# A change to a kernel

A Trainium2 kernel in raw Bass. Each change is traced through the code before it is run; then its result is given, and at the end why.

## The inputs

From the reference program:

~~~python
D_MODEL = 1024
BATCH = 1
SEQ = 512
DEPTH = 1
N_META = 16
CHUNK = 64
PAD = CHUNK - N_META
M_HEADS = 4
R_HEADS = 4
HEAD_DIM = D_MODEL // (M_HEADS + R_HEADS)
M_WIDTH = M_HEADS * HEAD_DIM
R_WIDTH = R_HEADS * HEAD_DIM
MIX_WIDTH = M_WIDTH + R_WIDTH
PROJ_WIDTH = 4 * M_WIDTH + 4 * R_WIDTH + 2 * M_HEADS
PEER_HEADS = 8
PEER_KEYS = 128
PEER_EXPERTS = PEER_KEYS * PEER_KEYS
PEER_TOPK = 16
PEER_QDIM = 256
PEER_TOKEN_BLOCK = 256
ROPE_BASE = 10000.0
EPS = 1e-6
kernel_name = "hymba_mlstm_retnet_peer_block"
F32 = jnp.float32
_drawn_inputs = setup_inputs
def setup_inputs(seed: int = 0) -> dict:
    key = jax.random.key(seed)
    ks = jax.random.split(key, 16)
    nrm = jax.random.normal
    x = nrm(ks[0], (BATCH, SEQ, D_MODEL), F32)
    meta_tokens = nrm(ks[1], (N_META, D_MODEL), F32)
    norm1_w = 1.0 + 0.01 * nrm(ks[2], (DEPTH, D_MODEL), F32)
    w_in = nrm(ks[3], (DEPTH, D_MODEL, PROJ_WIDTH), F32) * D_MODEL ** -0.5
    i_bias = 0.1 * nrm(ks[4], (DEPTH, M_HEADS), F32)
    f_bias = jnp.linspace(3.0, 6.0, M_HEADS, dtype=F32)[None, :] + 0.01 * nrm(ks[5], (DEPTH, M_HEADS), F32)
    gate_bias = jnp.concatenate([i_bias, f_bias], axis=-1)
    m_norm_w = 1.0 + 0.01 * nrm(ks[6], (DEPTH, M_WIDTH), F32)
    r_norm_w = 1.0 + 0.01 * nrm(ks[7], (DEPTH, R_WIDTH), F32)
    w_out = nrm(ks[8], (DEPTH, MIX_WIDTH, D_MODEL), F32) * MIX_WIDTH ** -0.5
    norm2_w = 1.0 + 0.01 * nrm(ks[9], (DEPTH, D_MODEL), F32)
    peer_w_query = nrm(ks[10], (DEPTH, D_MODEL, PEER_HEADS * PEER_QDIM), F32) * D_MODEL ** -0.5
    peer_sub_keys = nrm(ks[11], (DEPTH, 2, PEER_KEYS, PEER_QDIM // 2), F32) * (PEER_QDIM // 2) ** -0.5
    peer_w_down = nrm(ks[12], (DEPTH, PEER_EXPERTS, D_MODEL), F32) * D_MODEL ** -0.5
    peer_w_up = nrm(ks[13], (DEPTH, PEER_EXPERTS, D_MODEL), F32) * PEER_HEADS ** -0.5
    final_norm_w = 1.0 + 0.01 * nrm(ks[14], (D_MODEL,), F32)
    return {"x": x, "meta_tokens": meta_tokens, "norm1_w": norm1_w, "w_in": w_in,
            "gate_bias": gate_bias, "m_norm_w": m_norm_w, "r_norm_w": r_norm_w, "w_out": w_out,
            "norm2_w": norm2_w, "peer_w_query": peer_w_query, "peer_sub_keys": peer_sub_keys,
            "peer_w_down": peer_w_down, "peer_w_up": peer_w_up, "final_norm_w": final_norm_w}
def setup_inputs(seed=0):
    import zlib
    import numpy as np
    out = dict(_drawn_inputs(seed))
    spreads = {}
    factors = {'m_norm_w': 23.843, 'r_norm_w': 41.726, 'norm2_w': 21.29, 'final_norm_w': 33.123}
    for name, (base, spread) in spreads.items():
        noise = np.random.default_rng([zlib.crc32(name.encode()), seed]).standard_normal(out[name].shape)
        drawn = base * np.exp(spread * noise) if base else spread * noise
        out[name] = __import__('jax').numpy.asarray(drawn.astype(out[name].dtype))
    for name, factor in factors.items():
        out[name] = (out[name] * factor).astype(out[name].dtype)
    return out
~~~

## The kernel

This version passes the check below. Parts that the changes do not touch are left out, as marked.

~~~python
import math
from contextlib import ExitStack
import concourse.bass as bass
from concourse import mybir
F32 = mybir.dt.float32
F32R = mybir.dt.float32r
F16 = mybir.dt.float16
U32 = mybir.dt.uint32
ALU = mybir.AluOpType
ACT = mybir.ActivationFunctionType
AX = mybir.AxisListType
P = 128
D = 1024
KD = D // P
SEQ = 512
META = 16
TOK = SEQ + META
TT = SEQ // P
MH, RH = 4, 4
NH = MH + RH
PH = 8
TOPK = 16
EPS = 1e-6
# ... lines 24 to 29 stand in the diff
B_END = B_UP + P
RING = 4
LEAD = 2
PRE = 4
PLAIN = 12
BUILD = 16
POST = P - PRE - TT * (PLAIN + BUILD)
# ... lines 37 to 42 stand in the diff
T_COS, T_SIN, T_DEC = 0, TOK, 2 * TOK
T_SWAP = T_DEC + RH * TOK
T_ONE = T_SWAP + P
# ... lines 46 to 48 left out
def mixer_peer_kernel(nc, x, meta, w_blocks, w_gates, gate_bias, gains, final_gain, keys, ident_in, table_in, out):
    a_dram = nc.dram_tensor("act_scratch", (P, P, SEQ), F32, kind="Internal").ap()
    g_dram = nc.dram_tensor("gate_scratch", (P, P, SEQ), F32, kind="Internal").ap()
    ctx = ExitStack()
    with ctx:
        def sb(name, shape, dt=F32, scope=ctx):
            return scope.enter_context(nc.sbuf_tensor(name, shape, dt))
        def sem(name):
            return ctx.enter_context(nc.semaphore(name))
        raw = sb("raw", [P, RING, D])
        w_h = sb("w_h", [P, RING, D], F32R)
        w_l = sb("w_l", [P, RING, D], F32R)
        xt_h = sb("xt_h", [P, KD, TOK], F32R)
        xt_l = sb("xt_l", [P, KD, TOK], F32R)
        acc = sb("acc", [P, TT, D])
        ident = sb("ident", [P, P])
# ... lines 65 to 67 left out
        rstd = sb("rstd", [P, 16])
        fence_cell = sb("fence_cell", [P, 5])
        with ExitStack() as region:
            xn = sb("xn", [P, 2, D], scope=region)
            ntmp = sb("ntmp", [P, 2, KD, P], scope=region)
            junk = sb("junk", [P, D], scope=region)
# ... lines 74 to 85 left out
            route = sb("route", [P, 3, PH * TOPK], scope=region)
# ... lines 87 to 90 left out
        y_h = sb("y_h", [P, KD, SEQ], F32R)
        y_l = sb("y_l", [P, KD, SEQ], F32R)
        with ExitStack() as region:
# ... lines 94 to 96 left out
            vT = sb("vT", [P, TOK], scope=region)
# ... lines 98 to 101 left out
            decay = sb("decay", [P, S_WIDTH], scope=region)
# ... lines 103 to 108 left out
            hy = sb("hy", [P, SEQ], scope=region)
            q_raw = sb("q_raw", [P, SEQ], scope=region)
            k_raw = sb("k_raw", [P, TOK], scope=region)
# ... lines 112 to 127 stand in the diff
            a_out = sb("a_out", [P, 2, SEQ], scope=region)
            iota16 = sb("iota16", [P, P], F16, scope=region)
            gate_h = sb("gate_h", [P, P], scope=region)
# ... lines 131 to 137 left out
        ps = ctx.enter_context(nc.psum_tensor("ps", [P, 8, 512], F32))
        w_loaded = [sem(f"w_loaded{i}") for i in range(RING)]
        w_hi, w_lo, w_used = sem("w_hi"), sem("w_lo"), sem("w_used")
        x_loaded = [sem(f"x_loaded{i}") for i in range(TT + 1)]
        c_loaded = sem("c_loaded")
        t_loaded = sem("t_loaded")
        nt_r, nt_xn, nt_tr, nt_f, nt_hi, nt_lo = (sem(n) for n in ("nt_r", "nt_xn", "nt_tr", "nt_f", "nt_hi", "nt_lo"))
        act_own, dve_own = sem("act_own"), sem("dve_own")
        wg_split_h, wg_split = sem("wg_split_h"), sem("wg_split")
        g_mm, g_an, g_ln, g_u, g_ut, g_ready = (sem(n) for n in ("g_mm", "g_an", "g_ln", "g_u", "g_ut", "g_ready"))
        pj_ev, s_done, p_done, pv_done, den_abs = (sem(n) for n in ("pj_ev", "s_done", "p_done", "pv_done", "den_abs"))
# ... lines 149 to 155 stand in the diff
            sem(n) for n in ("chunk_free", "dist_ready", "exp_ready", "route_ready", "route_tr", "oh_ready", "gm_done", "g_ev"))
        a_ready = sem("a_ready")
# ... lines 158 to 167 stand in the diff
                return v if isinstance(v, int) else sp.snap(v)
            def load_weights(q, u):
# ... lines 170 to 174 left out
                if isinstance(q, int):
                    src = w_blocks[b, :, :]
                else:
                    src = w_blocks[bass.ds(b, 1), :, :].rearrange("o p n -> p (o n)")
# ... lines 179 to 264 left out
        def _(pool):
# ... lines 266 to 270 left out
            for h in range(NH + 1):
                for s in range(4):
# ... lines 273 to 275 left out
                    if s == 0 and 1 <= h <= MH:
                        pool.wait_ge(d_done, h)
                        for j in range(TT):
                            blk = decay[:, S_AT[j]:S_AT[j] + P]
# ... lines 280 to 291 stand in the diff
                for u in range(RING):
                    split_low(q, u)
        @block.scalar
        def _(act):
            own = [0]
            def link(ins):
                own[0] += 1
                ins.then_inc(act_own, 1)
                act.wait_ge(act_own, own[0])
            def split_high(q, u, first=False):
                act.wait_ge(w_loaded[u], q * 16 + 16)
                if not first:
                    act.wait_ge(w_used, q * RING + (u - RING + 1))
                nc.scalar.copy(w_h[:, u, :], raw[:, u, :]).then_inc(w_hi, 1)
            def high(b):
                split_high(b // RING, b % RING, first=b < RING)
            def inv_rms(src, n, scratch, ready, rows=P):
                link(nc.scalar.activation(scratch, src, ACT.Square, accum_out=sums[0:rows, n:n + 1]))
                link(nc.scalar.activation(sums[0:rows, n:n + 1], sums[0:rows, n:n + 1], ACT.Ln, bias=EPS, scale=1.0 / D))
                nc.scalar.activation(rstd[0:rows, n:n + 1], sums[0:rows, n:n + 1], ACT.Exp, scale=-0.5).then_inc(ready, 1)
            def high_xt(n):
# ... lines 313 to 320 stand in the diff
                src = acc[:, n, :] if n < TT else mt[:, :]
                rows = P if n < TT else META
                inv_rms(src, n, junk[0:rows, :], nt_r, rows)
                if n == TT:
                    act.wait_ge(c_loaded, 64)
                    nc.scalar.copy(wg_h[:, :], wg[:, :]).then_inc(wg_split_h, 1)
# ... lines 327 to 338 left out
            for h in range(NH + 1):
# ... lines 340 to 343 left out
                if h >= 1:
# ... lines 345 to 350 left out
                    if g < MH:
# ... lines 352 to 359 left out
                        nc.scalar.activation(decay[0:META, S_AT[TT]:S_WIDTH], ps[0:META, 5, :], ACT.Exp,
                                             bias=u_col[0:META, TT, g:g + 1], scale=-1.0)
                        nc.scalar.activation(floor[:, :], ps[:, 6, :], ACT.Exp, scale=-1.0).then_inc(d_done, 1)
# ... lines 363 to 368 stand in the diff
                        if h >= 2:
                            act.wait_ge(s_done, h - 1)
                        nc.scalar.copy(qT[:, pair, :], ps[:, 0, :]).then_inc(pj_ev, 1)
                    else:
                        if h > MH:
                            act.wait_ge(rope_done, h - MH)
                        nc.scalar.copy(q_raw[:, :], ps[:, 0, :]).then_inc(pj_ev, 1)
# ... lines 376 to 383 stand in the diff
                    if g < MH:
                        nc.scalar.activation(hden[:, :], ps[:, 3, :], ACT.Abs).then_inc(den_abs, 1)
                    else:
                        nc.scalar.copy(hx[:, :], ps[:, 7, :]).then_inc(x_ready, 1)
# ... lines 388 to 395 stand in the diff
                if h < NH:
                    high(4 * h + 3 + LEAD)
                    act.wait_ge(w_used, 4 * h + 4)
                    if h >= 2:
                        act.wait_ge(y_ready, h - 1)
                    if is_m:
                        nc.scalar.activation(og[:, pair, :], ps[:, 1, :], ACT.Exp, scale=-1.0).then_inc(pj_ev, 1)
                    else:
                        nc.scalar.copy(og[:, pair, :], ps[:, 1, :]).then_inc(pj_ev, 1)
                        act.wait_ge(pj_ev, 4 * h + 4)
                        nc.scalar.activation(eg[:, :], og[:, pair, :], ACT.Exp, scale=-1.0).then_inc(o_exp, 1)
                if h >= 1:
                    act.wait_ge(var_done, h)
                    link(nc.scalar.activation(hsq[:, :], ps[:, 3, :], ACT.Ln, bias=EPS))
# ... lines 410 to 423 stand in the diff
                    act.wait_ge(w_used, i * 2 + (B_QUERY + p + 1))
                    if not first:
                        act.wait_ge(sc_done, i * 2 + (p - 1))
                    nc.scalar.copy(qx[:, p, :], ps[:, p, :]).then_inc(qx_ready, 1)
                for p in range(2):
# ... lines 429 to 431 left out
                    nc.scalar.copy(sc[:, p, :, :], ps[:, 2 + p, :].rearrange("p (t n) -> p t n", t=TT)).then_inc(sc_ev, 1)
# ... lines 433 to 446 left out
            def down_tile(q, u, first=False):
                split_high(q + (B_DOWN // RING + (u + LEAD) // RING), (u + LEAD) % RING)
                gelu(q, u, first)
# ... lines 450 to 481 left out
            def up_tile(q, u):
                split_high(q + (B_UP // RING + (u + LEAD) // RING), (u + LEAD) % RING)
                high_ga(q + (u + LEAD) // RING, (u + LEAD) % RING, first=isinstance(q, int) and q == 0 and u < LEAD)
# ... lines 485 to 496 left out
        def _(dve):
            own = [0]
            def link(ins):
                own[0] += 1
                ins.then_inc(dve_own, 1)
                dve.wait_ge(dve_own, own[0])
            def scale_rows(n):
                src = acc[:, n, :] if n < TT else (mt[:, :] if n == TT else acc[:, n - TT - 1, :])
                rows = META if n == TT else P
# ... lines 506 to 520 stand in the diff
                t = n if n <= TT else n - TT - 1
# ... lines 522 to 528 stand in the diff
                scale_rows(n)
                if n == TT:
                    dve.wait_ge(wg_split_h, 1)
                    nc.vector.tensor_tensor(wg_l[:, :], wg[:, :], wg_h[:, :].bitcast(F32), ALU.subtract).then_inc(wg_split, 1)
# ... lines 533 to 538 left out
            low_xt(TT)
            dve.wait_ge(t_loaded, 32)
# ... lines 541 to 550 stand in the diff
            dve.wait_ge(g_ln, 1)
            link(nc.vector.scalar_tensor_tensor(gl[:, META:TOK], gf[:, META:TOK], 0.0, hxc[0:MH, :], ALU.min, ALU.subtract))
            link(nc.vector.scalar_tensor_tensor(gl[:, 0:META], gf[:, 0:META], 0.0, rot[0:MH, 0:META], ALU.min, ALU.subtract))
            link(nc.vector.tensor_tensor_scan(gs, g1, gl, 0.0, ALU.mult, ALU.add))
            link(nc.vector.tensor_tensor(gu, gi, gs, ALU.subtract))
# ... lines 556 to 563 stand in the diff
                    gp = g % 2
                    if g >= MH:
                        dve.wait_ge(sw_done, g - MH + 1)
                        if g >= 2:
                            dve.wait_ge(s_done, g - 1)
                        cos, sin = table_cols(T_COS, TOK), table_cols(T_SIN, TOK)
                        link(nc.vector.tensor_tensor(rot[:, 0:SEQ], ps[:, 5, :], sin[:, 0:SEQ], ALU.mult))
# ... lines 571 to 577 stand in the diff
                        dve.wait_ge(o_exp, g - MH + 1)
                        link(nc.vector.tensor_scalar(eg[:, :], eg[:, :], 1.0, None, ALU.add))
                        link(nc.vector.reciprocal(eg[:, :], eg[:, :]))
                        link(nc.vector.tensor_tensor(og[:, gp, :], og[:, gp, :], eg[:, :], ALU.mult))
                    if g >= 1:
                        dve.wait_ge(y_hi, g)
                        nc.vector.tensor_tensor(y_l[:, g - 1, :], hy[:, :], y_h[:, g - 1, :].bitcast(F32), ALU.subtract).then_inc(y_lo, 1)
# ... lines 585 to 599 left out
                    if g < MH:
# ... lines 601 to 605 left out
                        nc.vector.tensor_tensor(hx[:, :], ps[:, 7, :], hden[:, :], ALU.mult).then_inc(x_ready, 1)
                    dve.wait_ge(mean_done, g + 1)
                    nc.vector.tensor_tensor(hxc[:, :], hx[:, :], ps[:, 4, :], ALU.subtract).then_inc(xc_ready, 1)
                    dve.wait_ge(rstd_done, g + 1)
                    head_gain = gain[:, 2 * KD + g:2 * KD + g + 1]
                    if g < MH:
                        nc.vector.scalar_tensor_tensor(hy[:, :], hxc[:, :], head_gain, hsq[:, :], ALU.mult, ALU.mult).then_inc(y_ready, 1)
                    else:
                        link(nc.vector.scalar_tensor_tensor(hxc[:, :], hxc[:, :], head_gain, hsq[:, :], ALU.mult, ALU.mult))
# ... lines 615 to 634 stand in the diff
                dve.wait_ge(semaphore, value)
                nc.vector.tensor_copy(fence_cell[:, 1 + cell:2 + cell], fence_cell[:, 0:1])
            class Steps:
                def __init__(self, index, size):
                    self.index, self.size, self.start, self.n = index, size, own[0], 0
                def step(self, ins):
                    self.n += 1
                    ins.then_inc(dve_own, 1)
# ... lines 643 to 676 left out
            with dve.Fori(0, TT) as r:
# ... lines 678 to 737 left out
                for n in range(P // BATCH):
# ... lines 739 to 741 left out
                    for c in range(BATCH):
# ... lines 743 to 746 left out
                        last = nc.vector.tensor_scalar(onehot[:, slot, 2, c, :], iota16[:, :], route_t[:, 1, t:t + 1], gate_l[:, t:t + 1],
# ... lines 748 to 750 left out
            def weigh(q, u, first=False):
                dve.wait_ge(ag_loaded[u], q * 32 + 32)
                if not first:
                    dve.wait_ge(ga_lo, q * RING + (u - 1))
                nc.vector.tensor_tensor(ga[:, u % 2, :], a_in[:, u, :], g_in[:, u, :], ALU.mult).then_inc(ga_done, 1)
                dve.wait_ge(ga_hi, q * RING + (u + 1))
                nc.vector.tensor_tensor(y_l[:, u, :], ga[:, u % 2, :], y_h[:, u, :].bitcast(F32), ALU.subtract).then_inc(ga_lo, 1)
            for u in range(RING):
                weigh(0, u, first=u < 2)
# ... lines 760 to 773 stand in the diff
        @block.tensor
        def _(pe):
            def three(out_ap, stat, mov, first=True, last=True):
                for i, (s_, m_) in enumerate(((stat[0], mov[0]), (stat[0], mov[1]), (stat[1], mov[0]))):
                    ins = nc.tensor.matmul(out_ap, s_, m_, start=first and i == 0, stop=last and i == 2)
                return ins
            def project(u, bank, width=SEQ, cols=slice(0, SEQ), at=0):
                for k in range(KD):
                    ws = (w_h[:, u, k * P:(k + 1) * P], w_l[:, u, k * P:(k + 1) * P])
                    ins = three(ps[:, bank, at:at + width], ws, (xt_h[:, k, cols], xt_l[:, k, cols]), k == 0, k == KD - 1)
                return ins
            def norm_tile(n):
                rows = META if n == TT else P
                pe.wait_ge(nt_xn, n + 1)
# ... lines 788 to 796 stand in the diff
                norm_tile(n)
# ... lines 798 to 809 stand in the diff
                hp = h % 2
                def block_of(s):
                    b = 4 * h + s
                    pe.wait_ge(w_lo, b + 1)
                    if b >= 2:
                        pe.wait_ge(pj_ev, b - 1)
                    return b
# ... lines 817 to 827 stand in the diff
                        pe.wait_ge(rstd_done, g)
                    if g < MH:
                        pe.wait_ge(d_done, g + 1)
                    else:
                        pe.wait_ge(rope_done, g - MH + 1)
                    for j, (bank, at) in enumerate(((3, 0), (4, 0), (6, 0), (4, COLS[1]))):
                        nc.tensor.matmul(ps[:, bank, at:at + COLS[j]], kT[:, gp, j * P:(j + 1) * P], qT[:, gp, j * P:SEQ], start=True, stop=True)
# ... lines 835 to 844 stand in the diff
                        ins = nc.tensor.matmul(ps[:, bank, :], meta_stat, probs[0:META, S_AT[TT]:S_WIDTH], start=True, stop=False)
                        for j in range(TT):
                            ins = nc.tensor.matmul(ps[:, bank, j * P:SEQ], stats[j], probs[:, S_AT[j]:S_AT[j + 1]],
                                                   start=False, stop=j == TT - 1)
                        return ins
                    if g < MH:
                        over_keys(3, table_cols(T_ONE, P, META), [table_cols(T_ONE, P)] * TT)
# ... lines 852 to 866 stand in the diff
                if h < NH:
# ... lines 868 to 873 stand in the diff
                        ins.then_inc(bc_done, 1)
                    else:
                        pe.wait_ge(pj_ev, 4 * h + 3)
# ... lines 877 to 886 stand in the diff
            def add_rows(u, slot, first, last, order=range(TT), before={}):
                for t in order:
                    if t in before:
                        before[t]()
                    cols = slice(t * P, (t + 1) * P)
                    for i, (y_, w_) in enumerate(((y_h, w_h), (y_h, w_l), (y_l, w_h))):
                        for half in range(2):
# ... lines 894 to 913 stand in the diff
                        pe.wait_ge(sc_ev, i * 2 + (p - 1))
                    for t in range(TT):
                        ins = nc.tensor.matmul(ps[:, 2 + p, t * P:(t + 1) * P], qx[:, p, t * P:(t + 1) * P], keys_t[:, p, :],
                                               start=True, stop=True)
                    ins.then_inc(sc_done, 1)
# ... lines 919 to 923 left out
            def down_tile(q, u, first=False, between={}):
                pe.wait_ge(w_lo, q * RING + (B_DOWN + u + 1))
                if not first:
                    pe.wait_ge(a_ready, q * RING + (u - 1))
                for k in range(KD):
                    ws = (w_h[:, u, k * P:(k + 1) * P], w_l[:, u, k * P:(k + 1) * P])
                    ins = three(ps[:, u % 2, :], ws, (xt_h[:, k, 0:SEQ], xt_l[:, k, 0:SEQ]), k == 0, k == KD - 1)
                    if k in between:
                        between[k]()
                ins.then_inc(w_used, 1)
# ... lines 934 to 946 stand in the diff
                        pe.wait_ge(g_ev, r * (P // BATCH) + (n - 1))
                    for c in range(BATCH):
                        for part in (1, 2):
                            ins = nc.tensor.matmul(ps[:, 2 + n % 2, c * P:(c + 1) * P], onehot[:, n % 2, 0, c, :],
                                                   onehot[:, n % 2, part, c, :], start=part == 1, stop=part == 2)
                    ins.then_inc(gm_done, 1)
                for i in range(BUILD // RING):
                    for u in range(RING):
                        n0 = (i * RING + u) * PER_TILE
                        step = KD // PER_TILE
                        between = {step * (k + 1) - 2: (lambda n=n0 + k: gate_batch(n)) for k in range(PER_TILE)}
# ... lines 958 to 962 left out
            def up_tile(q, u, first=False, last=False):
                pe.wait_ge(w_lo, q * RING + (B_UP + u + 1))
                pe.wait_ge(ga_lo, q * RING + (u + 1))
                if first:
                    add_rows(u, u, first, last, order=(1, 2, 3, 0),
                             before={0: lambda: pe.wait_ge(a_ready, P)}).then_inc(w_used, 1)
                else:
                    add_rows(u, u, first, last).then_inc(w_used, 1)
            for u in range(RING):
                up_tile(0, u, first=u == 0)
# ... lines 973 to 980 stand in the diff
    pos = np.concatenate([np.arange(META, META + SEQ), np.arange(META)]).astype(np.float32)
    half = P // 2
    inv = (np.float32(10000.0) ** (-np.arange(half, dtype=np.float32) / np.float32(half))).astype(np.float32)
    ang = (pos[None, :] * inv[:, None]).astype(np.float32)
    cos, sin = np.cos(ang.astype(np.float64)), np.sin(ang.astype(np.float64))
# ... lines 986 to 998 left out
def kernel(x, meta_tokens, norm1_w, w_in, gate_bias, m_norm_w, r_norm_w, w_out, norm2_w,
# ... lines 1000 to 1002 left out
    from concourse.bass_utils import run_bass_kernel_spmd
    def columns(w):
# ... lines 1005 to 1010 stand in the diff
    by_head = np.concatenate([w_in0[:, c:c + P] for c in head_cols], axis=1)
    down = np.asarray(peer_w_down)[0].reshape(P, P, KD, P).transpose(1, 3, 2, 0).reshape(P, P, D)
    up = np.asarray(peer_w_up)[0].reshape(P, P, D).transpose(1, 0, 2)
    arrays = {
        "x": np.asarray(x),
# ... lines 1016 to 1023 stand in the diff
        "keys": np.asarray(peer_sub_keys)[0].transpose(2, 0, 1),
        "ident": np.eye(P, dtype=np.float32),
# ... lines 1026 to 1037 left out
~~~

## The check

Each version is built for the chip and then run in the instruction-level simulator with its race detector on. The run must end, and the outputs must be finite and agree with the reference within bounds. A version can fail by a data race, a semaphore race, a deadlock, NaN or inf, wrong values, a read of memory that it has not written, or a refusal by the build. The simulator fills memory that was never written with NaN and refuses most reads of bytes that still belong to an earlier tile.

## Change 1, to the kernel above

~~~diff
--- before.py
+++ after.py
@@ -24,6 +24,7 @@
 SCALE = P ** -0.5
 GSCALE = 4096.0
 B_OUT = 4 * NH
+B_OUT2 = B_OUT + 4
 B_QUERY = B_OUT + KD
 B_DOWN = B_QUERY + 2 * PH
 B_UP = B_DOWN + P
@@ -37,6 +38,10 @@
 PIECES = 8
 BATCH = 4
 PER_TILE = P // BATCH // BUILD
+FIRST = 272
+REST = TOK - FIRST
+F_ROW = 32
+G_ROWS = F_ROW + MH
 COLS = [SEQ - P * j for j in range(TT)]
 S_AT = [sum(COLS[:j]) for j in range(TT + 1)]
 S_WIDTH = S_AT[TT] + SEQ
@@ -112,16 +117,19 @@
             rot = sb("rot", [P, TOK], scope=region)
             gm = sb("gm", [MH, 2, TOK], scope=region)
             u_col = sb("u_col", [P, TT + 1, MH], scope=region)
-            wg = sb("wg", [P, KD * 2 * MH], scope=region)
-            wg_h = sb("wg_h", [P, KD * 2 * MH], F32R, scope=region)
-            wg_l = sb("wg_l", [P, KD * 2 * MH], F32R, scope=region)
-            gb = sb("gb", [MH, 2], scope=region)
+            wg = sb("wg", [P, KD * G_ROWS], scope=region)
+            wg_h = sb("wg_h", [P, KD * G_ROWS], F32R, scope=region)
+            wg_l = sb("wg_l", [P, KD * G_ROWS], F32R, scope=region)
+            gb = sb("gb", [G_ROWS, 1], scope=region)
         with ExitStack() as region:
             qx = sb("qx", [P, 2, SEQ], scope=region)
             sc = sb("sc", [P, 2, TT, P], scope=region)
             t8v = sb("t8v", [P, TT, 2, TOPK], scope=region)
             t8i = sb("t8i", [P, TT, 2, TOPK], U32, scope=region)
             sc_rest = sb("sc_rest", [P, 2, TT, P], scope=region)
+            xn2 = sb("xn2", [P, 2, D], scope=region)
+            ntmp2 = sb("ntmp2", [P, 2, KD, P], scope=region)
+            junk_n2 = sb("junk_n2", [P, D], scope=region)
         with ExitStack() as region:
             gchunk = sb("gchunk", [P, P, P], scope=region)
             onehot = sb("onehot", [P, 2, 3, BATCH, P], F16, scope=region)
@@ -149,7 +157,7 @@
         x_ready, mean_done, xc_ready, sq_ready, var_done, rstd_done = (sem(n) for n in ("x_ready", "mean_done", "xc_ready", "sq_ready", "var_done", "rstd_done"))
         y_ready, y_hi, y_lo, o_exp = (sem(n) for n in ("y_ready", "y_hi", "y_lo", "o_exp"))
         vt_done, vt_ev, bc_done, d_done, masked, sw_done, rope_done = (sem(n) for n in ("vt_done", "vt_ev", "bc_done", "d_done", "masked", "sw_done", "rope_done"))
-        mix_added = sem("mix_added")
+        rows_done, mix_added = sem("rows_done"), sem("mix_added")
         qx_ready, sc_done, sc_ev, sc_used = (sem(n) for n in ("qx_ready", "sc_done", "sc_ev", "sc_used"))
         iota_ready = sem("iota_ready")
         chunk_free, dist_ready, exp_ready, route_ready, route_tr, oh_ready, gm_done, g_ev = (
@@ -158,10 +166,12 @@
         a_stored = [sem(f"a_stored{i}") for i in range(2)]
         ag_loaded = [sem(f"ag_loaded{i}") for i in range(RING)]
         ga_done, ga_hi, ga_lo = (sem(n) for n in ("ga_done", "ga_hi", "ga_lo"))
-        f_loaded, res_added, f_r, f_done, stored = (sem(n) for n in ("f_loaded", "res_added", "f_r", "f_done", "stored"))
+        up_rows_done, f_loaded, res_added, f_r, f_done, stored = (sem(n) for n in ("up_rows_done", "f_loaded", "res_added", "f_r", "f_done", "stored"))
         block = ctx.enter_context(nc.Block())
         def table_cols(at, n, rows=P):
             return table[0:rows, at:at + n]
+        def norm_bank(n):
+            return 2 * (n % 2) if n <= TT else 2 * (n - TT - 1)
         @block.sync
         def _(sp):
             def known(v):
@@ -280,12 +290,12 @@
                             last = nc.gpsimd.affine_select(out=blk, in_=blk, compare_op=ALU.is_ge, fill=0.0, base=0,
                                                            pattern=[[1, P]], channel_multiplier=-1)
                         last.then_inc(masked, 1)
-            for b in range(B_OUT + LEAD, B_OUT + RING):
+            for b in range(B_OUT + LEAD, B_QUERY):
                 split_low(b // RING, b % RING)
-            pool.wait_ge(w_used, B_OUT + 1)
+            pool.wait_ge(y_lo, NH)
             nc.gpsimd.iota(iota16[:, :], [[1, P]], base=0, channel_multiplier=0,
                            allow_small_or_imprecise_dtypes=True).then_inc(iota_ready, 1)
-            with pool.Fori(B_OUT // RING + 1, B_DOWN // RING) as q:
+            with pool.Fori(B_QUERY // RING, B_DOWN // RING) as q:
                 for u in range(RING):
                     split_low(q, u)
             with pool.Fori(B_DOWN // RING, B_END // RING) as q:
@@ -313,8 +323,9 @@
                 t = n if n <= TT else n - TT - 1
                 cols = slice(t * P, t * P + P) if n != TT else slice(SEQ, TOK)
                 width = P if n != TT else META
+                tmp = ntmp if n <= TT else ntmp2
                 act.wait_ge(nt_f, n + 1)
-                nc.scalar.copy(xt_h[:, :, cols], ntmp[:, n % 2, :, 0:width]).then_inc(nt_hi, 1)
+                nc.scalar.copy(xt_h[:, :, cols], tmp[:, n % 2, :, 0:width]).then_inc(nt_hi, 1)
             nc.scalar.preload_act_table_set("natural_log_exp_and_others")
             for n in range(TT + 1):
                 act.wait_ge(x_loaded[n], 16)
@@ -363,6 +374,9 @@
                     if g >= 1:
                         act.wait_ge(y_ready, g)
                         nc.scalar.copy(y_h[:, g - 1, :], hy[:, :]).then_inc(y_hi, 1)
+                if h == NH:
+                    for b in range(B_OUT + LEAD, B_OUT2):
+                        high(b)
                 if h < NH:
                     act.wait_ge(w_used, 4 * h + 1)
                     if is_m:
@@ -376,8 +390,8 @@
                     high(4 * h + 1 + LEAD)
                     act.wait_ge(w_used, 4 * h + 2)
                     dst = kT[:, pair, :] if is_m else k_raw[:, :]
-                    nc.scalar.copy(dst[:, 0:SEQ], ps[:, 1, :])
-                    nc.scalar.copy(dst[:, SEQ:TOK], ps[:, 2, 0:META]).then_inc(pj_ev, 1)
+                    nc.scalar.copy(dst[:, 0:FIRST], ps[:, 1, 0:FIRST])
+                    nc.scalar.copy(dst[:, FIRST:TOK], ps[:, 2, 0:REST]).then_inc(pj_ev, 1)
                 if h >= 1:
                     g = h - 1
                     act.wait_ge(pv_done, g + 1)
@@ -388,8 +402,8 @@
                 if h < NH:
                     high(4 * h + 2 + LEAD)
                     act.wait_ge(w_used, 4 * h + 3)
-                    nc.scalar.copy(vT[:, 0:SEQ], ps[:, 0, :])
-                    nc.scalar.copy(vT[:, SEQ:TOK], ps[:, 2, META:2 * META]).then_inc(pj_ev, 1)
+                    nc.scalar.copy(vT[:, 0:FIRST], ps[:, 0, 0:FIRST])
+                    nc.scalar.copy(vT[:, FIRST:TOK], ps[:, 2, REST:2 * REST]).then_inc(pj_ev, 1)
                 if h >= 1:
                     act.wait_ge(xc_ready, h)
                     nc.scalar.activation(hsq[:, :], hxc[:, :], ACT.Square).then_inc(sq_ready, 1)
@@ -410,14 +424,16 @@
                     nc.scalar.activation(hsq[:, :], hsq[:, :], ACT.Exp, scale=-0.5).then_inc(rstd_done, 1)
             act.wait_ge(y_ready, NH)
             nc.scalar.copy(y_h[:, NH - 1, :], hy[:, :]).then_inc(y_hi, 1)
-            for j in range(KD):
-                high(B_OUT + j + LEAD)
+            for b in range(B_OUT2, B_QUERY):
+                high(b)
             for n in range(TT + 1, 2 * TT + 1):
                 act.wait_ge(mix_added, n - TT)
-                inv_rms(acc[:, n - TT - 1, :], n, junk[:, :], nt_r)
-                if n >= TT + 3:
-                    high_xt(n - 2)
-            high_xt(2 * TT - 1)
+                inv_rms(acc[:, n - TT - 1, :], n, junk_n2[:, :], nt_r)
+                if n >= TT + 2:
+                    high_xt(n - 1)
+                if n == 2 * TT - 1:
+                    for b in range(B_QUERY, B_QUERY + LEAD):
+                        high(b)
             high_xt(2 * TT)
             def query(i, first=False):
                 for p in range(2):
@@ -506,15 +522,16 @@
                 dve.wait_ge(nt_r, n + 1)
                 if n >= 2:
                     dve.wait_ge(nt_tr, n - 1)
-                nc.vector.tensor_scalar(xn[0:rows, n % 2, :], src, rstd[0:rows, n:n + 1], None, ALU.mult).then_inc(nt_xn, 1)
+                nc.vector.tensor_scalar((xn if n <= TT else xn2)[0:rows, n % 2, :], src, rstd[0:rows, n:n + 1], None, ALU.mult).then_inc(nt_xn, 1)
             def apply_gain(n):
                 width = META if n == TT else P
                 g0 = 0 if n <= TT else KD
                 dve.wait_ge(nt_tr, n + 1)
                 if n >= 2:
                     dve.wait_ge(nt_lo, n - 1)
-                src = ps[:, 2 * (n % 2):2 * (n % 2) + 2, :].rearrange("p b (k c) -> p (b k) c", c=P)
-                nc.vector.tensor_tensor(ntmp[:, n % 2, :, 0:width], src[:, :, 0:width],
+                bank = norm_bank(n)
+                src = ps[:, bank:bank + 2, :].rearrange("p b (k c) -> p (b k) c", c=P)
+                nc.vector.tensor_tensor((ntmp if n <= TT else ntmp2)[:, n % 2, :, 0:width], src[:, :, 0:width],
                                         gain[:, g0:g0 + KD].unsqueeze(2).broadcast_to([P, KD, width]),
                                         ALU.mult).then_inc(nt_f, 1)
             def low_xt(n):
@@ -522,7 +539,8 @@
                 cols = slice(t * P, t * P + P) if n != TT else slice(SEQ, TOK)
                 width = P if n != TT else META
                 dve.wait_ge(nt_hi, n + 1)
-                nc.vector.tensor_tensor(xt_l[:, :, cols], ntmp[:, n % 2, :, 0:width], xt_h[:, :, cols].bitcast(F32),
+                tmp = ntmp if n <= TT else ntmp2
+                nc.vector.tensor_tensor(xt_l[:, :, cols], tmp[:, n % 2, :, 0:width], xt_h[:, :, cols].bitcast(F32),
                                         ALU.subtract).then_inc(nt_lo, 1)
             dve.wait_ge(c_loaded, 64)
             for n in range(TT + 1):
@@ -541,10 +559,13 @@
             gi, gf, gl = (probs[0:MH, k * TOK:(k + 1) * TOK] for k in range(3))
             gs, gu, g1 = (decay[0:MH, k * TOK:(k + 1) * TOK] for k in range(3))
             dve.wait_ge(g_mm, 1)
-            link(nc.vector.tensor_scalar(gi[:, META:TOK], ps[0:MH, 4, :], gb[:, 0:1], None, ALU.add))
-            link(nc.vector.tensor_scalar(gf[:, META:TOK], ps[0:MH, 5, :], gb[:, 1:2], None, ALU.add))
-            link(nc.vector.tensor_scalar(gi[:, 0:META], ps[0:MH, 6, 0:META], gb[:, 0:1], None, ALU.add))
-            link(nc.vector.tensor_scalar(gf[:, 0:META], ps[0:MH, 7, 0:META], gb[:, 1:2], None, ALU.add))
+            for gate, row in ((gi, 0), (gf, F_ROW)):
+                rows = slice(row, row + MH)
+                for dst, bank, cols in ((slice(META, META + FIRST), 4, slice(0, FIRST)),
+                                        (slice(META + FIRST, TOK), 5, slice(0, SEQ - FIRST)),
+                                        (slice(0, META), 5, slice(SEQ - FIRST, REST))):
+                    last = nc.vector.tensor_scalar(gate[:, dst], ps[rows, bank, cols], gb[rows, :], None, ALU.add)
+            link(last)
             nc.vector.scalar_tensor_tensor(hx[0:MH, :], gf[:, META:TOK], -1.0, gf[:, META:TOK], ALU.mult, ALU.min).then_inc(g_an, 1)
             nc.vector.scalar_tensor_tensor(rot[0:MH, 0:META], gf[:, 0:META], -1.0, gf[:, 0:META], ALU.mult, ALU.min).then_inc(g_an, 1)
             link(nc.vector.memset(g1, 1.0))
@@ -556,8 +577,8 @@
             link(nc.vector.tensor_tensor_scan(gm[:, 0, :], g1, gu, 0.0, ALU.mult, ALU.max))
             nc.vector.tensor_tensor(gm[:, 1, :], gm[:, 0, :], gs, ALU.add).then_inc(g_u, 1)
             dve.wait_ge(g_ut, 1)
-            nc.vector.tensor_copy(u_col[:, 0:TT, :], ps[:, 4, 0:TT * MH].rearrange("p (t h) -> p t h", h=MH))
-            nc.vector.tensor_copy(u_col[0:META, TT, :], ps[0:META, 4, TT * MH:(TT + 1) * MH]).then_inc(g_ready, 1)
+            nc.vector.tensor_copy(u_col[:, 0:TT, :], ps[:, 3, 0:TT * MH].rearrange("p (t h) -> p t h", h=MH))
+            nc.vector.tensor_copy(u_col[0:META, TT, :], ps[0:META, 3, TT * MH:(TT + 1) * MH]).then_inc(g_ready, 1)
             for h in range(NH + 1):
                 if h >= 1:
                     g = h - 1
@@ -571,7 +592,7 @@
                         link(nc.vector.tensor_tensor(qT[:, gp, :], q_raw[:, :], cos[:, 0:SEQ], ALU.mult))
                         link(nc.vector.tensor_tensor(qT[:, gp, :], qT[:, gp, :], rot[:, 0:SEQ], ALU.add))
                         nc.vector.tensor_tensor(rot[:, 0:SEQ], ps[:, 6, :], sin[:, 0:SEQ], ALU.mult)
-                        link(nc.vector.tensor_tensor(rot[:, SEQ:TOK], ps[:, 2, 32:32 + META], sin[:, SEQ:TOK], ALU.mult))
+                        link(nc.vector.tensor_tensor(rot[:, SEQ:TOK], ps[:, 4, P:P + META], sin[:, SEQ:TOK], ALU.mult))
                         link(nc.vector.tensor_tensor(kT[:, gp, :], k_raw[:, :], cos, ALU.mult))
                         nc.vector.tensor_tensor(kT[:, gp, :], kT[:, gp, :], rot[:, :], ALU.add).then_inc(rope_done, 1)
                     if g >= MH:
@@ -615,20 +636,22 @@
                         nc.vector.tensor_tensor(hy[:, :], hxc[:, :], og[:, gp, :], ALU.mult).then_inc(y_ready, 1)
             dve.wait_ge(y_hi, NH)
             nc.vector.tensor_tensor(y_l[:, NH - 1, :], hy[:, :], y_h[:, NH - 1, :].bitcast(F32), ALU.subtract).then_inc(y_lo, 1)
-            dve.wait_ge(w_used, B_QUERY)
-            for t in range(TT):
+            def add_sums(t, done, last_used, added):
+                if t < TT - 1:
+                    dve.wait_ge(done, t + 1)
+                else:
+                    dve.wait_ge(w_used, last_used)
                 for half in range(2):
                     dst = acc[:, t, half * 512:(half + 1) * 512]
                     last = nc.vector.tensor_tensor(dst, dst, ps[:, 2 * t + half, :], ALU.add)
-                last.then_inc(mix_added, 1)
-            for n in range(TT + 1, 2 * TT + 1):
-                scale_rows(n)
-                if n >= TT + 2:
-                    apply_gain(n - 1)
-                if n >= TT + 3:
-                    low_xt(n - 2)
+                last.then_inc(added, 1)
+            for t in range(TT):
+                add_sums(t, rows_done, B_QUERY, mix_added)
+                scale_rows(TT + 1 + t)
+                if t >= 1:
+                    apply_gain(TT + t)
+                    low_xt(TT + t)
             apply_gain(2 * TT)
-            low_xt(2 * TT - 1)
             low_xt(2 * TT)
             link(nc.vector.memset(fence_cell[:, 0:1], 0.0))
             def fence(semaphore, value, cell=0):
@@ -760,14 +783,9 @@
             with dve.Fori(1, P // RING) as q:
                 for u in range(RING):
                     weigh(q, u)
-            dve.wait_ge(w_used, B_END)
-            for t in range(TT):
-                for half in range(2):
-                    dst = acc[:, t, half * 512:(half + 1) * 512]
-                    last = nc.vector.tensor_tensor(dst, dst, ps[:, 2 * t + half, :], ALU.add)
-                last.then_inc(res_added, 1)
             dve.wait_ge(f_loaded, 16)
             for t in range(TT):
+                add_sums(t, up_rows_done, B_END, res_added)
                 n = 2 * TT + 1 + t
                 dve.wait_ge(f_r, t + 1)
                 nc.vector.scalar_tensor_tensor(acc[:, t, :], acc[:, t, :], rstd[:, n:n + 1], fgain[:, :], ALU.mult, ALU.mult).then_inc(f_done, 1)
@@ -788,9 +806,9 @@
                 if n >= 2:
                     pe.wait_ge(nt_f, n - 1)
                 for k in range(KD):
-                    bank = 2 * (n % 2) + k // 4
+                    bank = norm_bank(n) + k // 4
                     at = (k % 4) * P
-                    ins = nc.tensor.transpose(ps[:, bank, at:at + rows], xn[0:rows, n % 2, k * P:(k + 1) * P], ident[0:rows, 0:rows])
+                    ins = nc.tensor.transpose(ps[:, bank, at:at + rows], (xn if n <= TT else xn2)[0:rows, n % 2, k * P:(k + 1) * P], ident[0:rows, 0:rows])
                 ins.then_inc(nt_tr, 1)
             pe.wait_ge(c_loaded, 64)
             for n in range(TT + 1):
@@ -798,12 +816,19 @@
             pe.wait_ge(t_loaded, 32)
             pe.wait_ge(nt_lo, TT + 1)
             pe.wait_ge(wg_split, 1)
-            for bank, g0, cols in ((4, 0, slice(0, SEQ)), (5, MH, slice(0, SEQ)), (6, 0, slice(SEQ, TOK)), (7, MH, slice(SEQ, TOK))):
+            for bank, cols in ((4, slice(0, FIRST)), (5, slice(FIRST, TOK))):
                 for k in range(KD):
-                    at = k * 2 * MH + g0
-                    ins = three(ps[0:MH, bank, 0:cols.stop - cols.start], (wg_h[:, at:at + MH], wg_l[:, at:at + MH]),
+                    at = k * G_ROWS
+                    ins = three(ps[0:G_ROWS, bank, 0:cols.stop - cols.start], (wg_h[:, at:at + G_ROWS], wg_l[:, at:at + G_ROWS]),
                                 (xt_h[:, k, cols], xt_l[:, k, cols]), k == 0, k == KD - 1)
             ins.then_inc(g_mm, 1)
+            def out_rows(j, banks):
+                u = (B_OUT + j) % RING
+                for bank in banks:
+                    cols = slice((bank // 2) * P, (bank // 2 + 1) * P)
+                    ins = three(ps[:, bank, :], (y_h[:, j, cols], y_l[:, j, cols]),
+                                tuple(w_[:, u, (bank % 2) * 512:(bank % 2 + 1) * 512] for w_ in (w_h, w_l)), j == 0, j == KD - 1)
+                return ins
             for h in range(NH + 1):
                 is_m = h < MH
                 g, gp = h - 1, (h - 1) % 2
@@ -817,11 +842,12 @@
                 if h < NH:
                     b = block_of(0)
                     project(b % RING, 0).then_inc(w_used, 1)
-                if h == 0:
-                    pe.wait_ge(g_u, 1)
-                    for j in range(TT):
-                        nc.tensor.transpose(ps[:, 4, j * MH:(j + 1) * MH], decay[0:MH, TOK + META + j * P:TOK + META + (j + 1) * P], ident[0:MH, 0:MH])
-                    nc.tensor.transpose(ps[0:META, 4, TT * MH:(TT + 1) * MH], decay[0:MH, TOK:TOK + META], ident[0:MH, 0:MH]).then_inc(g_ut, 1)
+                if h == NH:
+                    pe.wait_ge(pj_ev, 4 * NH)
+                    pe.wait_ge(y_lo, 4)
+                    for j in range(4):
+                        pe.wait_ge(w_lo, B_OUT + j + 1)
+                        out_rows(j, (0, 1))
                 if h >= 1:
                     pe.wait_ge(vt_ev, g + 1)
                     if g >= 1:
@@ -835,10 +861,11 @@
                     nc.tensor.matmul(ps[0:META, 5, :], kT[:, gp, SEQ:TOK], qT[:, gp, :], start=True, stop=True).then_inc(s_done, 1)
                 if h < NH:
                     b = block_of(1)
-                    project(b % RING, 1)
-                    if h > MH:
-                        pe.wait_ge(rope_done, h - MH)
-                    project(b % RING, 2, META, slice(SEQ, TOK), 0).then_inc(w_used, 1)
+                    project(b % RING, 1, FIRST, slice(0, FIRST))
+                    project(b % RING, 2, REST, slice(FIRST, TOK), 0).then_inc(w_used, 1)
+                if h == NH:
+                    for j in range(4):
+                        out_rows(j, (2,))
                 if h >= 1:
                     pe.wait_ge(p_done, g + 1)
                     def over_keys(bank, meta_stat, stats):
@@ -852,15 +879,23 @@
                     over_keys(7, v_meta[:, gp, :], [v_tok[:, gp, j * P:(j + 1) * P] for j in range(TT)]).then_inc(pv_done, 1)
                 if h < NH:
                     b = block_of(2)
-                    project(b % RING, 0)
+                    project(b % RING, 0, FIRST, slice(0, FIRST))
                     pe.wait_ge(pj_ev, 4 * h + 2)
-                    project(b % RING, 2, META, slice(SEQ, TOK), META).then_inc(w_used, 1)
+                    project(b % RING, 2, REST, slice(FIRST, TOK), REST).then_inc(w_used, 1)
+                if h == NH:
+                    for j in range(2):
+                        out_rows(j, (5,))
                 if h >= 1:
                     pe.wait_ge(x_ready, g + 1)
                     nc.tensor.matmul(ps[:, 4, :], table_cols(T_MEAN, P), hx[:, :], start=True, stop=True).then_inc(mean_done, 1)
                 if h < NH:
                     b = block_of(3)
                     project(b % RING, 1).then_inc(w_used, 1)
+                if h == NH:
+                    for j in range(4):
+                        if j >= 2:
+                            out_rows(j, (5,))
+                    out_rows(0, (6,))
                 if h >= 1:
                     pe.wait_ge(sq_ready, g + 1)
                     nc.tensor.matmul(ps[:, 3, :], table_cols(T_MEAN, P), hsq[:, :], start=True, stop=True).then_inc(var_done, 1)
@@ -868,6 +903,11 @@
                     if is_m:
                         if h == 0:
                             pe.wait_ge(g_u, 1)
+                            for j in range(TT):
+                                nc.tensor.transpose(ps[:, 3, j * MH:(j + 1) * MH],
+                                                    decay[0:MH, TOK + META + j * P:TOK + META + (j + 1) * P], ident[0:MH, 0:MH])
+                            nc.tensor.transpose(ps[0:META, 3, TT * MH:(TT + 1) * MH], decay[0:MH, TOK:TOK + META],
+                                                ident[0:MH, 0:MH]).then_inc(g_ut, 1)
                         for bank, row in ((5, 0), (6, 1)):
                             ins = nc.tensor.matmul(ps[:, bank, :], table[0:MH, T_SEL + h * P:T_SEL + (h + 1) * P], gm[:, row, META:TOK],
                                                    start=True, stop=True)
@@ -877,10 +917,8 @@
                         swap = table_cols(T_SWAP, P)
                         nc.tensor.matmul(ps[:, 5, :], swap, q_raw[:, :], start=True, stop=True)
                         nc.tensor.matmul(ps[:, 6, :], swap, k_raw[:, 0:SEQ], start=True, stop=True)
-                        nc.tensor.matmul(ps[:, 2, 32:32 + META], swap, k_raw[:, SEQ:TOK], start=True, stop=True).then_inc(sw_done, 1)
+                        nc.tensor.matmul(ps[:, 4, P:P + META], swap, k_raw[:, SEQ:TOK], start=True, stop=True).then_inc(sw_done, 1)
                     pe.wait_ge(pj_ev, 4 * h + 3)
-                    if h == 0:
-                        pe.wait_ge(g_ready, 1)
                     for j in range(TT):
                         nc.tensor.transpose(ps[:, 7, j * P:(j + 1) * P], vT[:, j * P:(j + 1) * P], ident[:, :])
                     nc.tensor.transpose(ps[0:META, 4, 0:P], vT[:, SEQ:TOK], ident[:, :]).then_inc(vt_done, 1)
@@ -894,20 +932,42 @@
                             ins = nc.tensor.matmul(ps[:, 2 * t + half, :], y_[:, slot, cols], w_[:, u, half * 512:(half + 1) * 512],
                                                    start=first and i == 0, stop=last and i == 2)
                 return ins
-            pe.wait_ge(y_lo, NH)
-            for j in range(KD):
-                pe.wait_ge(w_lo, B_OUT + j + 1)
-                add_rows(j % RING, j, j == 0, j == KD - 1).then_inc(w_used, 1)
-            pe.wait_ge(mix_added, TT)
-            for n in range(TT + 1, 2 * TT + 1):
-                norm_tile(n)
+            for j in range(1, 4):
+                out_rows(j, (6,))
+            for j in range(4):
+                out_rows(j, (7,))
+            pe.wait_ge(rstd_done, NH)
+            for j in range(4):
+                out_rows(j, (3, 4)).then_inc(w_used, 1)
+            for t in range(TT):
+                for j in range(4, KD):
+                    if t == 0:
+                        pe.wait_ge(w_lo, B_OUT + j + 1)
+                        if j == KD - 1:
+                            pe.wait_ge(y_lo, NH)
+                    ins = out_rows(j, (2 * t, 2 * t + 1))
+                    if t == TT - 1:
+                        ins.then_inc(w_used, 1)
+                    elif j == KD - 1:
+                        ins.then_inc(rows_done, 1)
+                if t >= 1:
+                    norm_tile(TT + t)
+            half = SEQ // 2
+            pe.wait_ge(nt_lo, TT + 3)
+            for p in range(2):
+                pe.wait_ge(w_lo, B_QUERY + p + 1)
+                project(p, p, half, slice(0, half))
+            norm_tile(2 * TT)
             pe.wait_ge(nt_lo, 2 * TT + 1)
             def query(i, u0, first=False):
                 for p in range(2):
                     pe.wait_ge(w_lo, i * 2 + (B_QUERY + p + 1))
                     if not first:
                         pe.wait_ge(qx_ready, i * 2 + (p - 1))
-                    project(u0 + p, p).then_inc(w_used, 1)
+                    if first:
+                        project(u0 + p, p, half, slice(half, SEQ), half).then_inc(w_used, 1)
+                    else:
+                        project(u0 + p, p).then_inc(w_used, 1)
                 for p in range(2):
                     pe.wait_ge(qx_ready, i * 2 + (p + 1))
                     if not first:
@@ -934,13 +994,17 @@
             for u in range(RING):
                 down_tile(0, u, first=u < 2)
             with pe.Fori(0, TT) as r:
-                with pe.Fori(0, PLAIN // RING) as i:
+                with pe.Fori(0, PLAIN // RING - 1) as i:
                     for u in range(RING):
                         down_tile(r * ((PLAIN + BUILD) // RING) + i + PRE // RING, u)
-                pe.wait_ge(route_ready, r + 1)
-                for i in range(3):
-                    ins = nc.tensor.transpose(ps[:, 4, i * P:(i + 1) * P], route[:, i, :], ident[:, :])
-                ins.then_inc(route_tr, 1)
+                def turn_routing():
+                    pe.wait_ge(route_ready, r + 1)
+                    for i in range(3):
+                        ins = nc.tensor.transpose(ps[:, 4, i * P:(i + 1) * P], route[:, i, :], ident[:, :])
+                    ins.then_inc(route_tr, 1)
+                for u in range(RING):
+                    down_tile(r * ((PLAIN + BUILD) // RING) + (PLAIN + PRE) // RING - 1, u,
+                              between={0: turn_routing} if u == RING - 2 else {})
                 def gate_batch(n):
                     pe.wait_ge(oh_ready, r * (P // BATCH) + (n + 1))
                     if n >= 2:
@@ -973,8 +1037,16 @@
             with pe.Fori(1, P // RING - 1) as q:
                 for u in range(RING):
                     up_tile(q, u)
-            for u in range(RING):
-                up_tile(P // RING - 1, u, last=u == RING - 1)
+            for t in range(TT):
+                for u in range(RING):
+                    if t == 0:
+                        pe.wait_ge(w_lo, B_END - RING + u + 1)
+                        pe.wait_ge(ga_lo, P - RING + u + 1)
+                    ins = add_rows(u, u, False, u == RING - 1, order=(t,))
+                    if t == TT - 1:
+                        ins.then_inc(w_used, 1)
+                    elif u == RING - 1:
+                        ins.then_inc(up_rows_done, 1)
 def _tables():
     import numpy as np
     tab = np.zeros((P, T_END), np.float32)
@@ -1005,6 +1077,11 @@
         w = np.asarray(w)
         n = w.shape[1] // P
         return w.reshape(KD, P, n, P).transpose(2, 1, 0, 3).reshape(n, P, D)
+    def gate_rows(g):
+        rows = np.zeros(g.shape[:-1] + (G_ROWS,), g.dtype)
+        rows[..., :MH] = g[..., :MH]
+        rows[..., F_ROW:] = g[..., MH:]
+        return rows
     w_in0 = np.asarray(w_in)[0]
     head_cols = [part * MH * P + h * P for h in range(MH) for part in range(4)]
     head_cols += [(4 + part) * RH * P + h * P for h in range(RH) for part in range(4)]
@@ -1016,8 +1093,8 @@
         "meta": np.asarray(meta_tokens),
         "w_blocks": np.concatenate([columns(by_head), np.asarray(w_out)[0].reshape(KD, P, D),
                                     columns(np.asarray(peer_w_query)[0]), down, up], axis=0),
-        "w_gates": w_in0[:, 4 * (MH + RH) * P:].reshape(KD, P, 2 * MH).transpose(1, 0, 2).reshape(P, KD * 2 * MH),
-        "gate_bias": np.asarray(gate_bias).reshape(2, MH).T,
+        "w_gates": gate_rows(w_in0[:, 4 * (MH + RH) * P:]).reshape(KD, P, G_ROWS).transpose(1, 0, 2).reshape(P, KD * G_ROWS),
+        "gate_bias": gate_rows(np.asarray(gate_bias)).reshape(G_ROWS, 1),
         "gains": np.concatenate([np.asarray(norm1_w).reshape(KD, P), np.asarray(norm2_w).reshape(KD, P),
                                  np.asarray(m_norm_w).reshape(MH, P), np.asarray(r_norm_w).reshape(RH, P)], axis=0).T,
         "final_gain": np.broadcast_to(np.asarray(final_norm_w)[None], (P, D)),
~~~

### Trace

1. The diff, in its order.
- Constants: `B_OUT2`=36, `FIRST`=272, `REST`=256, `F_ROW`=32, `G_ROWS`=36.
- `wg`, `wg_h`, `wg_l` widen from 64 to 288 columns, and `gb` becomes [36,1].
- `xn2`, `ntmp2`, `junk_n2` join the query region. `rows_done`, `up_rows_done`, `norm_bank` are new.
- Pool: low splits to 39, then `wait_ge(y_lo, NH)`, then `iota`.
- ACT: K and V are evacuated as 272+256. Highs 34-35 move earlier, and the norm order changes.
- DVE: gate reads from banks 4 and 5, `u_col` from bank 3, the rope's meta part from `ps[:, 4, P:P + META]`, and `add_sums`.
- PE: gate matmuls into 36 rows, `out_rows` spread through pass `h == NH`, bank 2 shared by the K and V tails, swap tail in bank 4, waits on `rope_done` and `g_ready` removed, split first query, `turn_routing`, last up tiles by token tile.
- Host: `gate_rows`.

2. Gates. `gate_rows` puts the input gate in rows 0-3 and the forget gate in rows 32-35. The matmul writes 36 partitions. DVE reads `ps[32:36, ...]` with `gb[32:36]`, its only SBUF input, so the rule on two SBUF inputs in different quadrants is not met. Columns: sequence 0-271 from bank 4, 272-511 from bank 5 columns 0-239, meta from 240-255. These match `slice(FIRST, TOK)`. The last of six writes carries the link, and DVE is a strict FIFO. Correct values.

3. Are `xn2`, `ntmp2`, `junk_n2` placed over live bytes? The query region held about 13 KiB, so they lie at roughly 13-33 KiB, over mixer tiles. Their first writers follow `rows_done` 1 (through `mix_added` for ACT). PE raises that after `wait_ge(y_lo, NH)`, hence after the last `hy` reads. `xn` and `ntmp` would have lain over the still-used `y_h`; they are no longer used for n>4. `iota16` lies beyond the 64 KiB `gchunk`, and its wait on `y_lo` 8 covers the mixer. Closed.

4. Weight ring. ACT high(34) needs `w_used` 31 and high(35) needs 32, both reached in head 7. PE at h=8 asks `w_lo` up to 36. High(36) needs `w_used` 33, from `out_rows(j, (3, 4))` after `rstd_done` 8. High(39) needs 36, from j=3. PE then waits for 37-40. `y_lo` 8 needs `y_hi` 8, which ACT raises before high(36). No cycle.

5. Output banks in pass 8. Banks 0,1 follow `pj_ev` 32; bank 2 has its V read done (`pj_ev` 31). Bank 5 is opened after `p_done` 8, bank 6 likewise, bank 7 after `x_ready` 8. Banks 3,4 follow `rstd_done` 8, and the DVE read of the mean in bank 4 precedes `sq_ready`. Each bank's group starts with j=0 and ends with j=7, with no second group between. Closed.

6. Second norm, run by hand.
- t=0: `rows_done` 1, add on banks 0,1, scale 5.
- t=1: `rows_done` 2, add on banks 2,3, scale 6; PE `norm_tile(5)` writes banks 0,1 after `nt_xn` 6, which follows the add. DVE gain 5 needs `nt_tr` 6, and low 5 needs ACT's `high_xt(5)` at n=6, after `nt_r` 7.
- t=2: tile 6 in banks 2,3. ACT n=7 gives `nt_r` 8, high_xt(6), then high(40), which waits `w_used` 37, raised at t=3, j=4.
- t=3: `w_used` reaches 40, so the last add runs; tile 7 in banks 4,5. PE projects half a query after `nt_lo` 7, which covers columns 0-255. Tile 8 uses banks 6,7 after `nt_xn` 9.

The second query half starts a new group in the same bank. Per the Trainium skill's PSUM page, `first_mm` clears bits and not data, so the finished half survives. This part ends well.

7. K and V tails. K uses bank 1 (272) and bank 2 columns 0-255. V uses bank 0 and bank 2 columns 256-511, behind `pe.wait_ge(pj_ev, 4 * h + 2)`, which orders the ACT read of the K tail. The next head's K waits `pj_ev` 4h+4, after V's 4h+3. Bank 2 is clean, so the swap tail had to leave it.

8. Where did the swap tail go, and what else touches bank 4? For h=4, PE issues swap matmuls into banks 5, 6 and `ps[:, 4, P:P + META]`, the last with `then_inc(sw_done, 1)`. Then `pe.wait_ge(pj_ev, 4 * h + 3)`, which ACT can meet without any DVE progress on this head's rope; then four transposes into bank 7 and `nc.tensor.transpose(ps[0:META, 4, 0:P], vT[:, SEQ:TOK], ...)` with `vt_done`. DVE in pass h=5, g=4, waits `sw_done` 1 and `s_done` 3, works on bank 5, then bank 6, and reads `ps[:, 4, P:P + META]` on all 128 partitions.
Is the transpose ordered against that read? PE waits for no `rope_done` until the scores of the next pass. DVE waits for no `vt_done` between `sw_done` and the read; the rope lines are printed in full. The bytes differ (columns 0-127 against 128-143), but both touch bank 4 in quadrant 0. The skill's PSUM page says a TensorE write and a VectorE read in the same bank and quadrant at once raise a collision even at disjoint columns, and that guarding must be by bank and quadrant.

9. Does something else close that pair? The removed `pe.wait_ge(rope_done, h - MH)` stood before a K tail at columns 0-15 of bank 2 while the rope read 32-47: a guard purely by bank. No counterpart stands before the bank-4 transpose. In time, DVE does several 512-column operations first, so the transpose usually finishes earlier, but no semaphore says so. It recurs for heads 4-7.

10. Bank 3 for `u_col`: the transposes follow `g_u`. The next bank-3 write is head 0's scores after `d_done` 1, whose ACT work takes `u_col` as bias. ACT's wait for `g_ready` is in omitted lines. The bank-4 wait on `g_ready` is no longer needed.

11. Later parts. The down-tile index r*7+3 equals the old last plain group. `turn_routing` waits `route_ready` inside plain tile 10 of 12; ACT's place for the exp is omitted, so that wait cannot be decided. Last up tiles: `up_rows_done` 1-3, then `w_used` B_END, each bank closed at u=3. ACT's `res_added` waits are omitted.

12. Weighing: arithmetic, space and ring counts hold as printed. The one printed fault is the unordered pair in bank 4, the PE `vT` meta transpose against the DVE rope read. It is a conflict by bank and not by byte, and it probably does not coincide in time, which leaves room for a pass. A stall at `route_ready` is only possible. The forecast is a report of unordered access in a PSUM bank, met first at head 4.

Verdict before the run: it fails with a data race (chance of passing: 42 in 100).

### Result

The version failed with a data race.

~~~text
PsumBankConflict: PSUM bank conflict (core 0): DVE READ(ps) and the earlier PE WRITE(ps) both use PSUM bank 4, partitions 0-31, and nothing orders them: the earlier instruction is PE instruction #917 and engine DVE is only synchronized with PE instructions through #912.
Prior Instruction I-4415 :  PE Matmult out=[dt.float32@ps_set+2048:[[4096, 16], [1, 128]]] in=[dt.float32@ident_set:[[128, 128], [1, 128]], dt.float32@vT_set+512:[[528, 128], [1, 16]]] start_tensor_calc=True stop_tensor_calc=True is_transpose=True tile_size=(128, 32) tile_position=(0, 0)  update:S[vt_done]++1
Current Instruction I-2422 : DVE TensorTensor out=[dt.float32@rot_set+512:[[528, 128], [1, 16]]] in=[dt.float32@ps_set+2176:[[4096, 128], [1, 16]], dt.float32@table_set+1040:[[4064, 128], [1, 16]]] op=AluOpType.mult  update:S[dve_own]++1
~~~

## Trying a fix

Steps 8 and 9 found this pair. PE #912 is the `sw_done` matmul, #913-#916 are the bank-7 transposes and #917 is the `vT` tail. DVE's `rot` read of bank 4 knows only #912. The `vT` tail must wait for that head's `rope_done`.

~~~diff
--- before.py
+++ after.py
@@ -922,4 +922,6 @@
                     for j in range(TT):
                         nc.tensor.transpose(ps[:, 7, j * P:(j + 1) * P], vT[:, j * P:(j + 1) * P], ident[:, :])
+                    if not is_m:
+                        pe.wait_ge(rope_done, h - MH + 1)
                     nc.tensor.transpose(ps[0:META, 4, 0:P], vT[:, SEQ:TOK], ident[:, :]).then_inc(vt_done, 1)
             def add_rows(u, slot, first, last, order=range(TT), before={}):
~~~

`rope_done` follows the linked bank-4 read, so the transpose and everything behind `vt_done` come after it, for heads 4-7. The rope needs only `sw_done`, `s_done` and the previous head's finish, whose `var_done` PE has already issued, so no cycle forms. Space and counts stay unchanged. The remaining risk is a second fault in parts not yet reached: the early `route_ready` wait or the final `res_added` order, both resting on left-out lines. A pass is likely. Chance of passing: 77 in 100.

The patched version passed the check.

The run confirms that the one added wait removes the reported conflict, and that no second fault shows in the simulator; the patched version was not run on a chip. The patch cures the fault. It gives up the overlap of the meta transpose with the rope, and waits slightly longer than the bank-4 read needs, because `rope_done` also covers the two `kT` operations. The PE instructions behind the wait, such as the next head's `project(b % RING, 0)`, are held by it too.

## Why change 1 failed

The deciding rule is in the PSUM page of the Trainium skill: guard by bank and quadrant, not by bytes. Before the change the swap tail was in bank 2, where the wait on `rope_done` stood before the next K tail, and bank 4 held only the meta transpose at that point, so the rope read nothing there.

On a chip such an overlap raises `PSUM_COLLISION`, and the reader mostly gets wrong data. The operations DVE does first make overlap unlikely, but no semaphore excludes it; not run.

The trace in hindsight. Step 8 decided it by following `sw_done` to the rope read and finding the `vT` meta transpose in bank 4 unordered. Step 9 rightly ties the removed `rope_done` wait to a guard by bank.

Step 11 is false in "plain tile 10 of 12": `u == RING - 2` in the last group is index 10 from zero, the eleventh of twelve.

Step 7 is false in "so the swap tail had to leave it". Once `pj_ev` reaches 4h+3, ACT has read the V tail, and bank 2 is free until the next K tail. By the printed lines the swap tail could stay there, behind that wait and with the `rope_done` wait kept before the K tail.

Steps 10 and 11 rested in part on left-out ACT lines: the wait for `g_ready`, the place of the exp and the waits on `res_added`. The patched version keeps those lines unchanged, so its pass settles these doubts in the simulator. It likewise supports the other closings of steps 2 to 7. Step 12 left too much room for a pass: a checker of order does not need the accesses to coincide in time.

To carry over. When a change moves a small result into another PSUM bank, the wait that guarded its old place does not guard the new one unless it also stands before the other engine's access there. For the write and for the read of that result, look for any access by another engine to the new bank and quadrant that nothing orders before or after it, disjoint columns included.
